# A change to a kernel

A Trainium2 kernel in raw Bass for eight cores. Each change is traced through the code before it is run; then its result is given, and at the end why.

## The inputs

From the reference program:

~~~python
D_MODEL = 2048
BATCH = 16
SEQ = 2048
DEPTH = 1
PLE_DIM = 256
GLA_HEADS = 4
GLA_DK = D_MODEL // 16
GLA_DV = D_MODEL // 8
GLA_RANK = 16
GLA_TAU = 16.0
GLA_CHUNK = 64
SWA_Q_HEADS = 16
SWA_KV_HEADS = 4
SWA_HEAD_DIM = D_MODEL // 32
WINDOW = 128
D_FF = 4 * D_MODEL
EPS = 1e-6
NEG = -1e30
BRANCH_A_WIDTH = GLA_HEADS * GLA_DV
BRANCH_B_WIDTH = SWA_Q_HEADS * SWA_HEAD_DIM
SPLIT_SIZES = [
    GLA_HEADS * GLA_DK,
    GLA_HEADS * GLA_DK,
    GLA_HEADS * GLA_DV,
    GLA_HEADS * GLA_DV,
    GLA_RANK,
    SWA_Q_HEADS * SWA_HEAD_DIM,
    SWA_KV_HEADS * SWA_HEAD_DIM,
    SWA_KV_HEADS * SWA_HEAD_DIM,
    D_MODEL,
    D_MODEL,
]
IN_WIDTH = sum(SPLIT_SIZES)
SPLITS = [int(s) for s in np.cumsum(SPLIT_SIZES)[:-1]]
kernel_name = "hybrid_gla_swa_sink_alibi_block"
def setup_inputs(seed: int = 0) -> dict:
    key = jax.random.key(seed)
    ks = jax.random.split(key, 20)
    f32 = jnp.float32
    def nrm(k, shape, scale):
        return jax.random.normal(k, shape, f32) * scale
    def gain(k, shape):
        return 1.0 + 0.05 * jax.random.normal(k, shape, f32)
    return {
        "x": nrm(ks[0], (BATCH, SEQ, D_MODEL), 1.0),
        "p": nrm(ks[1], (DEPTH, BATCH, SEQ, PLE_DIM), 1.0),
        "norm_mix": gain(ks[2], (DEPTH, D_MODEL)),
        "w_in": nrm(ks[3], (DEPTH, D_MODEL, IN_WIDTH), D_MODEL ** -0.5),
        "w_decay": nrm(ks[4], (DEPTH, GLA_RANK, GLA_HEADS * GLA_DK), GLA_RANK ** -0.5),
        "b_decay": nrm(ks[5], (DEPTH, GLA_HEADS * GLA_DK), 0.1),
        "gla_norm": gain(ks[6], (DEPTH, GLA_DV)),
        "attn_sinks": nrm(ks[7], (DEPTH, SWA_Q_HEADS), 0.5),
        "w_branch_a": nrm(ks[8], (DEPTH, BRANCH_A_WIDTH, D_MODEL), BRANCH_A_WIDTH ** -0.5),
        "w_branch_b": nrm(ks[9], (DEPTH, BRANCH_B_WIDTH, D_MODEL), BRANCH_B_WIDTH ** -0.5),
        "w_out": nrm(ks[10], (DEPTH, D_MODEL, D_MODEL), D_MODEL ** -0.5),
        "norm_mlp": gain(ks[11], (DEPTH, D_MODEL)),
        "w_up": nrm(ks[12], (DEPTH, D_MODEL, D_FF), D_MODEL ** -0.5),
        "w_down": nrm(ks[13], (DEPTH, D_FF, D_MODEL), D_FF ** -0.5),
        "norm_ple": gain(ks[14], (DEPTH, D_MODEL)),
        "w_ple_gate": nrm(ks[15], (DEPTH, D_MODEL, D_MODEL), D_MODEL ** -0.5),
        "w_ple_proj": nrm(ks[16], (DEPTH, PLE_DIM, D_MODEL), PLE_DIM ** -0.5),
        "norm_final": gain(ks[17], (D_MODEL,)),
    }
~~~

## The kernel

This version passes the check below. Parts that the changes do not touch are left out, as marked.

~~~python
import math
import numpy as np
import concourse.bass as bass
import concourse.mybir as mybir
from concourse.bass_utils import run_bass_kernel_spmd
F32 = mybir.dt.float32
I32 = mybir.dt.int32
BF16 = mybir.dt.bfloat16
AF = mybir.ActivationFunctionType
ALU = mybir.AluOpType
AX = mybir.AxisListType
D = 2048
T = 512
EPS = 1e-6
N_CORES = 8
SLOPES = [2.0 ** (-8.0 * (h + 1) / 16.0) for h in range(16)]
INF = float("inf")
C_GAIN, C_SINK, C_GN, C_TRI, C_DIST, C_ID, C_END = 0, 64, 80, 336, 464, 720, 848
A_QT, A_KT, A_VT, A_G2 = 0, 4096, 8192, 16384
A_YAT, A_YBT = 24576, 32768
A_PB0, A_PTB0, A_T = 40960, 45056, 49152
A_ATT_END = 55296
A_XB = 32768
A_STG = A_ATT_END
QUARTER = 1152
NSTG = 5
A_END = A_STG + NSTG * QUARTER * 4
SLAB = 4608
RING = 3
MORE = 2
CONV_TILES = 3
SAME_ENG_WAR = False
def _esz(dt):
    return 2 if dt == BF16 else 4
def _iv(ap):
    pat = ap.ap
    row = pat[0][0]
    off = ap.offset
    lo = off % row if row > 0 else off
    ext = 1
    for s, c in pat[1:]:
        ext += (c - 1) * abs(s)
    e = _esz(ap.dtype)
    name = ap.tensor.name
    if name.startswith("bank"):
        return (name, 0, 2048)
    return (name, lo * e, (lo + ext) * e)
def _fsz(ap):
    n = 1
    for s, c in ap.ap[1:]:
        n *= c
    return n
class _Eng:
    def __init__(self, name, sem):
        self.name = name
        self.sem = sem
        self.count = 0
        self.waited = {}
        self.ops = []
        self.t = 0.0
class Sched:
    def __init__(self, nc):
        self.nc = nc
        self.eng = {}
        for n in ("pe", "act", "dve", "pool", "sp"):
            self.eng[n] = _Eng(n, nc.alloc_semaphore("prog_" + n))
        self.segs = {}
        self.tok_t = {}
        self.dma_t = 0.0
    def _split(self, key, x):
        L = self.segs.setdefault(key, [])
        for i, s in enumerate(L):
            if s[0] < x < s[1]:
                L.insert(i + 1, [x, s[1], s[2], dict(s[3])])
                s[1] = x
                return
    def _cover(self, key, lo, hi):
        self._split(key, lo)
        self._split(key, hi)
        return [s for s in self.segs.setdefault(key, []) if s[0] >= lo and s[1] <= hi]
# ... lines 81 to 96 left out
    def _commit(self, tok, reads, writes):
# ... lines 98 to 102 left out
        for (key, lo, hi) in writes:
            L = self.segs.setdefault(key, [])
# ... lines 105 to 109 left out
    def _fill(self, key, lo, hi, w, rtok):
        L = self.segs.setdefault(key, [])
# ... lines 112 to 124 left out
    def _waits(self, e, toks):
        need = {}
        for (sem, v), kind in toks:
# ... lines 128 to 133 left out
        for sem, v in need.items():
            if e.waited.get(sem, 0) < v:
                e.waited[sem] = v
                out.append((sem, v))
        return out
    def _when(self, e, toks):
        t = 0.0
        for tok, kind in toks:
            x = self.tok_t.get(tok, 0.0)
            if tok[0] is not e.sem:
                x += 0.12
            elif e.name == "pe":
                continue
            if x > t:
                t = x
        return t
    def ready(self, en, reads=(), writes=()):
        e = self.eng[en]
        return self._when(e, self._deps([_iv(a) for a in reads], [_iv(a) for a in writes]))
    def op(self, en, fn, reads=(), writes=(), signal=True, extra=(), cost=0.1):
        e = self.eng[en]
        r = [_iv(a) for a in reads]
        w = [_iv(a) for a in writes]
        toks = self._deps(r, w) + [(t, "w") for t in extra]
        waits = self._waits(e, toks)
        tok = (e.sem, e.count + 1)
        if signal:
            e.count += 1
        e.pending = not signal
        e.t = max(e.t, self._when(e, toks)) + cost
        self.tok_t[tok] = e.t + (0.12 if en == "pe" else 0.0)
        e.ops.append((waits, fn, (e.sem, 1) if signal else None))
        self._commit(tok, r, w)
        return tok
    def dma(self, en, out, in_, dsem, nbytes, sb_reads=(), sb_writes=(), extra=()):
        e = self.eng[en]
        r = [_iv(a) for a in sb_reads]
        w = [_iv(a) for a in sb_writes]
        toks = self._deps(r, w) + [(t, "w") for t in extra]
        if dsem[1] > 0:
            toks.append(((dsem[0], dsem[1]), "w"))
        waits = self._waits(e, toks)
        dsem[1] += 16
        tok = (dsem[0], dsem[1])
        e.t = max(e.t, self._when(e, toks)) + 0.06
        self.dma_t = max(self.dma_t, e.t) + nbytes / 330e3
        self.tok_t[tok] = self.dma_t + 2.0
        kw = {"max_dma_last_dim": 8192} if en == "pool" else {}
        e.ops.append((waits, (lambda g, o=out, i=in_: g.dma_start(out=o, in_=i, **kw)), (dsem[0], 16)))
        self._commit(tok, r, w)
        return tok
    def wait_only(self, en, toks):
        e = self.eng[en]
        waits = self._waits(e, [(t, "w") for t in toks])
        if waits:
            e.ops.append((waits, None, None))
    def emit(self, en, g):
        for waits, fn, inc in self.eng[en].ops:
            for sem, v in waits:
                g.wait_ge(sem, v)
            if fn is None:
                continue
            ins = fn(g)
            if inc is not None:
                ins.then_inc(inc[0], inc[1])
def _slab_plan():
    P = []
    def simple(name, w, c0, kc=16, ncols=256, r0=0):
        P.append((name, [(w, r0, kc, c0, ncols, 0, ncols)]))
    for j in range(2):
        simple("gq%d" % j, "w_in", 256 * j)
    for j in range(2):
        simple("gk%d" % j, "w_in", 512 + 256 * j)
    for j in range(4):
        simple("gv%d" % j, "w_in", 1024 + 256 * j)
    for j in range(4):
        simple("gr%d" % j, "w_in", 2048 + 256 * j)
    for i in range(4):
        pcs = []
        for cc in range(2):
            c = 2 * i + cc
            ha = c if c < 4 else 8 + (c - 4)
            hb = ha + 4
            pcs.append(("w_in", 0, 16, 3088 + 64 * ha, 64, 128 * cc, 256))
            pcs.append(("w_in", 0, 16, 3088 + 64 * hb, 64, 128 * cc + 64, 256))
        P.append(("sq%d" % i, pcs))
    simple("sk", "w_in", 4112)
    simple("sv", "w_in", 4368)
    for br, gcol in (("a", 4624), ("b", 6672)):
        for j in range(4):
            simple("g%s%d" % (br, 2 * j), "w_in", gcol + 512 * j)
            simple("g%s%d" % (br, 2 * j + 1), "w_in", gcol + 512 * j + 256)
            simple("%s%d" % (br, j), "w_branch_" + br, 512 * j, kc=8, ncols=512)
    for j in range(8):
        simple("wo%d" % j, "w_out", 256 * j)
    for q in range(4):
        for j in range(8):
            simple("up%d_%d" % (q, j), "w_up", 2048 * q + 256 * j)
        for j in range(8):
            simple("dn%d_%d" % (q, j), "w_down", 256 * j, r0=16 * q)
    for j in range(8):
        P.append(("pg%d" % j, [("w_ple_gate", 0, 16, 256 * j, 256, 0, 256),
                               ("w_ple_proj", 0, 2, 256 * j, 256, 4096, 256)]))
    return P
def _slab_len(pcs):
    return max(off - off % rl + kc * rl for (_, _, kc, _, _, off, rl) in pcs)
def pack_slabs(w):
    plan = _slab_plan()
    wf = np.zeros((len(plan), 128, SLAB), np.float32)
    for s, (name, pcs) in enumerate(plan):
        for (wn, r0, kc, c0, n, off, rl) in pcs:
            base = off - off % rl
            dv = wf[s][:, base:base + kc * rl].reshape(128, kc, rl)
            src = w[wn].reshape(-1, 128, w[wn].shape[1])
            dv[:, :, off % rl:off % rl + n] = src[r0:r0 + kc, :, c0:c0 + n].transpose(1, 0, 2)
    return wf
nc_sched_holder = []
def build(n_seq=2, seq_len=2048):
    NTOK = n_seq * seq_len
    NT = NTOK // T
    TPS = seq_len // T
    nc = bass.Bass("TRN2", target_bir_lowering=False)
    plan = _slab_plan()
    NS = len(plan)
    slab_n = [_slab_len(p[1]) for p in plan]
    x_d = nc.dram_tensor("x", [NT, 128, 16, T], F32, kind="ExternalInput").ap()
    p_d = nc.dram_tensor("p", [NT, 128, 2, T], F32, kind="ExternalInput").ap()
    cst_d = nc.dram_tensor("cst", [128, C_END], F32, kind="ExternalInput").ap()
    wdx_d = nc.dram_tensor("wdx", [17, 512], F32, kind="ExternalInput").ap()
    wgz_f = nc.dram_tensor("wgz_f", [128, 256], F32, kind="ExternalInput").ap()
    wf = nc.dram_tensor("wf", [NS, 128, SLAB], F32, kind="ExternalInput").ap()
    out_d = nc.dram_tensor("out", [NT, 128, 16, T], F32, kind="ExternalOutput").ap()
    wsc = nc.dram_tensor("wsc", [NS, 128, SLAB], BF16).ap()
    S = Sched(nc)
    pe, act_e, dve_e = S.eng["pe"], S.eng["act"], S.eng["dve"]
    A = nc.alloc_sbuf_tensor
    hT = A("hT", [128, 16, T], F32)
    U = [A("u%d" % i, [128, 16, T], BF16) for i in range(2)]
    ring = A("ring", [128, RING, SLAB], BF16)
    cst = A("cst_sb", [128, C_END], F32)
    smask = A("smask", [128, T], BF16)
    identb = A("identb", [128, 128], BF16)
    onesb = A("onesb", [128, 128], BF16)
    wdec = A("wdec", [32, 512], BF16)
    wgz = A("wgz", [128, 16, 16], BF16)
    Sst = A("Sst", [128, 4, 256], F32)
    Sbf = A("Sbf", [128, 4, 256], BF16)
    pT = A("pT", [128, 2, T], BF16)
    sqf = A("sqf", [128, 2, T], F32)
    acc = A("acc", [128, T], F32)
    accb = A("accb", [128, T], BF16)
    rB = A("rB", [128, 2, T], F32)
    fA = A("fA", [128, 4, T], F32)
    st = A("stats", [128, 256], F32)
    skx = A("skx", [128, 2, 640], BF16)
    svx = A("svx", [128, 5, 256], BF16)
    gzx = A("gzx", [32, T], BF16)
    arena = A("arena", [128, A_END // 2], BF16)
    banks = [nc.alloc_psum_tensor("bank%d" % i, [128, 512], F32) for i in range(8)]
    def view(base, off, nbytes, dt, pat=None, **kw):
        flat = base[:] if len(base.shape) == 2 else base[:].rearrange("p a b -> p (a b)")
        if base.dtype != BF16:
            flat = flat.bitcast(BF16)
        a = flat[:, off // 2:(off + nbytes) // 2]
        if dt != BF16:
            a = a.bitcast(dt)
        if pat:
            a = a.rearrange(pat, **kw)
        return a
    def av(off, nbytes, dt, pat=None, **kw):
        return view(arena, off, nbytes, dt, pat, **kw)
    qT = av(A_QT, 4096, BF16, "p (a b) -> p a b", a=4)
    kT = av(A_KT, 4096, BF16, "p (a b) -> p a b", a=4)
    vt = av(A_VT, 8192, BF16, "p (a b) -> p a b", a=4)
    G2 = av(A_G2, 8192, BF16, "p (a b) -> p a b", a=4)
    yaT = av(A_YAT, 8192, BF16, "p (a b) -> p a b", a=8)
    ybT = av(A_YBT, 8192, BF16, "p (a b) -> p a b", a=8)
    mgT = av(A_VT, 16384, BF16, "p (a b) -> p a b", a=16)
    Tt = [av(A_T + 2048 * i, 2048, F32) for i in range(3)]
    ybn = [av(A_T + 2048 * i, 2048, BF16) for i in range(2)]
    Pb = [av(o, 4096, BF16, "p (a b) -> p a b", a=8) for o in (A_PB0, A_G2)]
    PTb = [av(o, 4096, BF16, "p (a b) -> p a b", a=16) for o in (A_PTB0, A_G2 + 4096)]
    zz1 = av(A_VT, 8192, F32, "p (a b) -> p a b", a=8)
    actb = [av(16384 * i, 16384, BF16, "p (a b) -> p a b", a=16) for i in range(2)]
    xb = av(A_XB, 16384, F32, "p (a b) -> p a b", a=8)
    stg = [av(A_STG + 4 * QUARTER * i, 4 * QUARTER, F32) for i in range(NSTG)]
    ktm = [view(hT, 24576 + 1024 * i, 1024, BF16) for i in range(2)]
    gAT = [view(hT, 26624 + 1024 * i, 1024, BF16, "p (a b) -> p a b", a=4) for i in range(2)]
    yat = [view(hT, 28672 + 2048 * i, 2048, BF16) for i in range(2)]
    sqTs = [view(U[i], 0, 8192, BF16, "p (a b) -> p a b", a=8) for i in range(2)]
    zz0s = [view(U[i], 8192, 8192, F32, "p (a b) -> p a b", a=8) for i in range(2)]
    gains = cst[:, C_GAIN:C_GAIN + 64]
    sinks = cst[:, C_SINK:C_SINK + 16]
    gnb = cst[:, C_GN:C_GN + 256]
    trif = cst[:, C_TRI:C_TRI + 128]
    dist8 = cst[:, C_DIST:C_DIST + 256]
    identf = cst[:, C_ID:C_ID + 128]
    nsink = st[:, 240:256]
    def bcast(ap, n):
        return bass.AP(ap.tensor, ap.offset, [list(ap.ap[0]), [0, n]] + [list(d) for d in ap.ap[1:]])
    def mm(out, lhsT, rhs, start=True, stop=True, signal=True):
        return S.op("pe", lambda g: g.matmul(out, lhsT=lhsT, rhs=rhs, start=start, stop=stop),
                    reads=[lhsT, rhs], writes=[out], signal=signal, cost=max(64, _fsz(rhs)) / 2400.0 + 0.003)
    def tr(out, in_, ident, signal=True):
        return S.op("pe", lambda g: g.transpose(out, in_, ident), reads=[in_, ident], writes=[out], signal=signal,
                    cost=0.06)
    def act(out, in_, func, bias=None, scale=None, accum=None):
        kw = {}
        rd = [in_]
        wr = [out]
        c = (_fsz(in_) + 215) / 1200.0
        if bias is not None:
            kw["bias"] = bias
            if not isinstance(bias, (int, float)):
                rd.append(bias)
                c += 0.09
        if scale is not None:
            kw["scale"] = scale
            if not isinstance(scale, (int, float)):
                rd.append(scale)
                c += 0.09
        if accum is not None:
            kw["accum_out"] = accum
            wr.append(accum)
            c += 0.19
        return S.op("act", lambda g: g.activation(out=out, in_=in_, func=func, **kw), reads=rd, writes=wr, cost=c)
    def copy(eng, out, in_):
        if eng == "act":
            return act(out, in_, AF.Copy)
        n = _fsz(in_)
        if eng == "pool":
            c = n * 1.5e-3 + 0.15
        else:
            c = ((n if in_.tensor.name.startswith("bank") else n / 2) + 150) / 960.0
        return S.op(eng, lambda g: g.tensor_copy(out=out, in_=in_), reads=[in_], writes=[out], cost=c)
    def tt(out, in0, in1, op, eng="dve"):
        n = _fsz(in0)
        c = n * 2.2e-3 + 0.1 if eng == "pool" else (n + 150) / 960.0
        return S.op(eng, lambda g: g.tensor_tensor(out=out, in0=in0, in1=in1, op=op), reads=[in0, in1], writes=[out],
                    cost=c)
    def ts(out, in0, s1, s2, op0, op1=None, eng="dve"):
        rd = [in0] + [s for s in (s1, s2) if s is not None and not isinstance(s, (int, float))]
        c = (_fsz(in0) / 2 + 150) / 960.0
        if op1 is None:
            return S.op(eng, lambda g: g.tensor_scalar(out=out, in0=in0, scalar1=s1, scalar2=None, op0=op0),
                        reads=rd, writes=[out], cost=c)
        return S.op(eng, lambda g: g.tensor_scalar(out=out, in0=in0, scalar1=s1, scalar2=s2, op0=op0, op1=op1),
                    reads=rd, writes=[out], cost=c)
    def stt(out, in0, scalar, in1, op0, op1):
        rd = [in0, in1] + ([] if isinstance(scalar, (int, float)) else [scalar])
        return S.op("dve", lambda g: g.scalar_tensor_tensor(out=out, in0=in0, scalar=scalar, in1=in1, op0=op0, op1=op1),
                    reads=rd, writes=[out], cost=(_fsz(in0) + 160) / 960.0)
    def memset(ap, v, eng="dve"):
        return S.op(eng, lambda g: g.memset(ap, v), writes=[ap], cost=0.5)
    rot = {}
    def rotate(name, items):
        i = rot.get(name, 0)
        rot[name] = i + 1
        return items[i % len(items)]
    def dbank():
        return rotate("d", banks[0:4])
    def abank():
        return rotate("a", banks[4:8])
    def tmp():
        return rotate("f", [fA[:, i, :] for i in range(4)])
    def evac(out, in_):
        copy("act" if act_e.t <= dve_e.t else "dve", out, in_)
    streams = []
    background = []
    def poll():
        for s in list(streams):
            n = 0
            while s in streams and n < 2 and s[1]() <= pe.t + 0.2:
                advance(s)
                n += 1
    def advance(s):
        try:
            s[1] = next(s[0])
        except StopIteration:
            streams.remove(s)
    def spawn(gen):
        s = [gen, lambda: 0.0]
        streams.append(s)
        return s
    def drain(which=None):
        while True:
            live = [s for s in streams if which is None or s in which]
            if not live:
                return
            t, i = min((s[1](), i) for i, s in enumerate(live))
            assert t < INF
            advance(live[i])
    def after(reads=(), writes=(), cond=None):
        return lambda: INF if cond is not None and not cond() else S.ready("pe", reads, writes)
    def bg_step(n=1):
        for _ in range(n):
            while background:
                try:
                    next(background[0])
                    break
                except StopIteration:
                    background.pop(0)
    def sem(name):
        return [nc.alloc_semaphore(name), 0]
    xsem = [sem("xld%d" % i) for i in range(4)]
    osem = [sem("ost%d" % i) for i in range(4)]
    psem = sem("pld")
    S.dma("sp", cst[:], cst_d[:, :], sem("cld"), 128 * C_END * 4, sb_writes=[cst[:]])
    for g in range(4):
        dst = hT[:, 4 * g:4 * g + 4, :]
        S.dma("sp", dst, x_d[0][:, 4 * g:4 * g + 4, :], xsem[g], 1 << 20, sb_writes=[dst])
    S.dma("sp", fA[0:17, 0, :], wdx_d[:, :], sem("cld2"), 34816, sb_writes=[fA[0:17, 0, :]])
    S.dma("pool", wgz[:], wgz_f.rearrange("p (kc c) -> p kc c", kc=16), sem("gzl"), 131072, sb_writes=[wgz[:]])
    memset(onesb[:], 1.0)
    memset(smask[:], 1.0)
    memset(smask[:].rearrange("p (c i) -> p c i", c=4)[:, :, 0:1], 0.0)
    memset(gzx[:], 1.0)
    copy("dve", identb[:], identf)
    ts(nsink, sinks, -1.0, None, ALU.mult)
    rot["f"] = 1
    slots = [ring[:, i, :] for i in range(RING)]
    slots += [av(A_STG + 2 * SLAB * i, 2 * SLAB, BF16) for i in range(MORE)]
    rsem = [sem("ring%d" % i) for i in range(RING + MORE)]
    ssem = [sem("stg%d" % i) for i in range(NSTG)]
    wsem = [sem("wb%d" % i) for i in range(RING)]
    slab_ready = [()] * NS
    convq = []
    ld = {"n": 0, "stg": 0}
    total = NT * NS
    free = list(range(RING))
    more = list(range(RING, RING + MORE))
    slot = {}
    def convert(i, q0, q1, sb):
        dst = slots[slot[i]][:, q0:q1]
        src = stg[sb][:, 0:q1 - q0]
        en = min(("dve", "act", "pool"), key=lambda n: S.eng[n].t + {"dve": 0.75, "act": 1.15, "pool": 1.9}[n])
        copy(en, dst, src)
    def write_back(i):
        s = i % NS
        src = slots[slot[i]][:, 0:slab_n[s]]
        slab_ready[s] = (S.dma("sp", wsc[s][:, 0:slab_n[s]], src, wsem[slot[i]], 256 * slab_n[s], sb_reads=[src]),)
    def issue_slab():
        i = ld["n"]
# ... lines 477 to 480 left out
        if t <= back:
            for q0 in range(0, n, QUARTER):
# ... lines 483 to 486 left out
                if len(convq) >= NSTG:
                    flush_conv(len(convq) - NSTG + 1)
                S.dma("sp", dst, wf[s][:, q0:q1], ssem[sb], 512 * (q1 - q0), sb_writes=[dst])
                convq.append((i, lambda a=(i, q0, q1, sb): convert(*a)))
        else:
            dst = slots[slot[i]][:, 0:n]
            S.dma("sp", dst, wsc[s][:, 0:n], rsem[slot[i]], 256 * n, sb_writes=[dst], extra=slab_ready[s])
    def flush_conv(n):
        while n > 0 and convq:
            convq.pop(0)[1]()
            n -= 1
    use = {"n": 0, "mm": 0}
    def next_slab(expect):
        i = use["n"]
        use["n"] += 1
        assert plan[i % NS][0] == expect, (plan[i % NS][0], expect)
        while convq and convq[0][0] <= i:
            flush_conv(1)
        if i // NS == i % NS % CONV_TILES and NT > i // NS + 1:
            write_back(i)
        if i > 0:
            free.append(slot[i - 1])
        if more and ld["n"] >= CONV_TILES * NS and not convq:
            free.extend(more)
            del more[:]
        while free and ld["n"] < total:
            issue_slab()
        return slots[slot[i]]
    def sl3(sl, kc, n):
        return sl[:, 0:kc * n].rearrange("p (k c) -> p k c", k=kc)
    for _ in range(RING - 1):
        issue_slab()
    later = []
    def flush_later(all_=False, n=None):
        while later and (all_ or (n is not None and later[0][0] <= n) or later[0][1]() <= pe.t - 0.3):
            later.pop(0)[2]()
    def tick():
        use["mm"] += 1
        if use["mm"] % 6 == 0:
            if convq and convq[0][0] <= use["n"]:
                flush_conv(1)
            flush_later()
        if use["mm"] % 4 == 0:
            poll()
    def dense_b(pb, sl, kc, c0, rhs):
        for k in range(kc):
            mm(pb[:, :], lhsT=sl[:, k, c0:c0 + 128], rhs=rhs[:, k, :], start=(k == 0), stop=(k == kc - 1),
               signal=(k == kc - 1))
            tick()
        return pb
    def dense_a(pb, sl, u, m, half):
        for k in range(16):
            mm(pb[:, half * 256:(half + 1) * 256], lhsT=u[:, k, m * 128:(m + 1) * 128], rhs=sl[:, k, :],
               start=(k == 0), stop=(k == 15), signal=(k == 15))
            if k % 2:
                tick()
    def sq_add(k, src, eng="pool"):
        if k == 0:
            act(acc[:], src, AF.Square)
            return
        s = sqf[:, k % 2, :]
        act(s, src, AF.Square)
        tt(accb[:] if k == 15 else acc[:], acc[:], s, ALU.add, eng=eng)
    def rms(r):
        pb = abank()
        mm(pb[:, :], lhsT=onesb[:], rhs=accb[:])
        act(r, pb[:, :], AF.Ln, bias=EPS, scale=1.0 / D)
        act(r, r, AF.Exp, scale=-0.5)
    def gain(n, k):
        return gains[:, 16 * n + k:16 * n + k + 1]
    def mix_norm_bg(t):
        u = U[t % 2]
        for half in range(2):
            for i in range(2):
                dst = xb[:, 4 * i:4 * i + 4, :]
                while S.ready("sp", [], [dst]) > pe.t - 0.3:
                    yield
                c = 8 * half + 4 * i
                S.dma("sp", dst, x_d[t][:, c:c + 4, :], xsem[c // 4], 1 << 20, sb_writes=[dst])
                yield
            for k in range(8):
# ... lines 568 to 574 left out
        for k in range(8):
            stt(u[:, 8 + k, :], xb[:, k, :], gain(0, 8 + k), r, ALU.mult, ALU.mult)
            yield
        for i in range(2):
            dst = xb[:, 4 * i:4 * i + 4, :]
            while S.ready("sp", [], [dst]) > pe.t - 0.3:
                yield
            S.dma("sp", dst, x_d[t][:, 4 * i:4 * i + 4, :], xsem[i], 1 << 20, sb_writes=[dst])
            yield
        for k in range(8):
            stt(u[:, k, :], xb[:, k, :], gain(0, k), r, ALU.mult, ALU.mult)
            yield
    def load_p(t):
        S.dma("pool", pT[:], p_d[t], psem, 1 << 19, sb_writes=[pT[:]])
    def final_norm(t):
        yield after([accb[:]], [])
        r = rB[:, 1, :]
        rms(r)
        for k in (12, 13, 14, 15, 0, 1, 2, 3, 4, 5, 6, 7, 8, 9, 10, 11):
            yield lambda: S.ready("dve", [r, hT[:, k, :]], [])
            stt(hT[:, k, :], hT[:, k, :], gain(3, k), r, ALU.mult, ALU.mult)
            if k % 4 == 3:
                src = hT[:, k - 3:k + 1, :]
                later.append((0, lambda src=src: S.ready("sp", [src]), lambda src=src, k=k: S.dma(
                    "sp", out_d[t][:, k - 3:k + 1, :], src, osem[k // 4], 1 << 20, sb_reads=[src])))
    def decay_gen():
        pz = None
        for h in range(4):
            pz = abank()
            yield after([gzx[:]], [pz[:, :]])
            mm(pz[:, :], lhsT=wdec[0:17, h * 128:(h + 1) * 128], rhs=gzx[0:17, :])
            a, b, c = Tt
            act(a, pz[:, :], AF.Exp, scale=-1.0)
            act(b, a, AF.Ln, bias=1.0)
            yield lambda: S.ready("dve", [b], [c])
            S.op("dve", lambda g: g.tensor_tensor_scan(out=c, data0=smask[:], data1=b, initial=0.0, op0=ALU.mult,
                                                       op1=ALU.add),
                 reads=[smask[:], b], writes=[c], cost=1.2)
            yield lambda: S.ready("act", [c], [a])
            act(a, c, AF.Exp, scale=-1.0 / 16.0)
            act(b, c, AF.Exp, scale=1.0 / 16.0)
            yield lambda: S.ready("dve", [b], [qT])
            stt(qT[:, h, :], qT[:, h, :], 128.0 ** -0.5, a, ALU.mult, ALU.mult)
            tt(kT[:, h, :], kT[:, h, :], b, ALU.mult)
            copy("dve", st[:, 16 * h:16 * h + 4], a.rearrange("p (c i) -> p c i", c=4)[:, :, 127])
        decay_done[0] = True
    decay_done = [False]
    state_done = [0]
    y_done = [0]
    def gla_gen(m):
        tk = slice(m * 128, (m + 1) * 128)
        b = m % 2
        pk = abank()
        pkb = pk[:, 0:256].bitcast(BF16)
        yield after([kT[:, :, tk]], [pk[:, :], ktm[b]], lambda: decay_done[0])
        for h in range(4):
            tr(pkb[:, h * 128:(h + 1) * 128], kT[:, h, tk], identb[:], signal=(h == 3))
        evac(ktm[b], pkb)
        pa = abank()
        yield after([kT[:, :, tk], qT[:, :, tk]], [pa[:, :], gAT[b]])
        for h in range(4):
            mm(pa[:, h * 128:(h + 1) * 128], lhsT=kT[:, h, tk], rhs=qT[:, h, tk], signal=(h == 3))
        tt(gAT[b], pa[:, :].rearrange("p (a b) -> p a b", a=4), bcast(trif, 4), ALU.mult)
        yield after([gAT[b], Sbf[:], vt[:, m, :], ktm[b]], [], lambda: state_done[0] == m)
        po = [abank(), abank()]
        pd = [abank(), abank()]
        yield after([gAT[b], Sbf[:], vt[:, m, :], ktm[b]], [po[0][:, :], po[1][:, :]])
        for h in range(4):
            o = po[h // 2][:, (h % 2) * 256:(h % 2 + 1) * 256]
            mm(o, lhsT=gAT[b][:, h, :], rhs=vt[:, m, h * 256:(h + 1) * 256], start=True, stop=False, signal=False)
            mm(o, lhsT=qT[:, h, tk], rhs=Sbf[:, h, :], start=False, stop=True, signal=(h % 2 == 1))
        for h in range(4):
            mm(pd[h // 2][:, (h % 2) * 256:(h % 2 + 1) * 256], lhsT=ktm[b][:, h * 128:(h + 1) * 128],
               rhs=vt[:, m, h * 256:(h + 1) * 256], signal=(h % 2 == 1))
        for i2 in range(2):
            tt(Sst[:, 2 * i2:2 * i2 + 2, :], Sst[:, 2 * i2:2 * i2 + 2, :],
               pd[i2][:, :].rearrange("p (a b) -> p a b", a=2), ALU.add)
        for h in range(4):
            ts(Sst[:, h, :], Sst[:, h, :], st[:, 16 * h + m:16 * h + m + 1], None, ALU.mult)
        copy("act", Sbf[:], Sst[:])
        state_done[0] = m + 1
        x = st[:, 64:68]
        y = st[:, 68:72]
        w = st[:, 72:76]
        ssq = st[:, 76:80]
        for h in range(4):
            o = po[h // 2][:, (h % 2) * 256:(h % 2 + 1) * 256]
            act(Tt[2][:, 256 * (h % 2):256 * (h % 2) + 256], o, AF.Square, accum=ssq[:, h:h + 1])
        ts(x, ssq, 1.0 / 256.0, EPS, ALU.mult, ALU.add)
        ts(w.bitcast(I32), x.bitcast(I32), 1, None, ALU.logical_shift_right)
        ts(y.bitcast(I32), w.bitcast(I32), -1.0, float(0x5f3759df), ALU.mult, ALU.add)
        for it in range(3):
            s = 0.5 if it == 2 else 1.0
# ... lines 668 to 681 left out
    def swa_gen(u, first, sqT, zz):
# ... lines 683 to 711 left out
        for i2 in range(2):
# ... lines 713 to 717 left out
            for j in range(4):
                jj = 4 * i2 + j
                for hh in halves:
                    cnt += 1
                    tr(ppb[:, (2 * j + hh) * 128:(2 * j + hh + 1) * 128], Pb[b][:, jj, hh * 128:(hh + 1) * 128],
                       identb[:], signal=(cnt == n_tr))
            dst = PTb[b][:, 8 * i2:8 * i2 + 8, :]
            if k0:
                evac(dst.rearrange("p (j h) q -> p j h q", h=2)[:, :, 1, :],
                     ppb.rearrange("p (j h q) -> p j h q", j=4, h=2)[:, :, 1, :])
            else:
                evac(dst, ppb.rearrange("p (a b) -> p a b", a=8))
        tt(st[:, so + 40:so + 48], st[:, so + 24:so + 32], st[:, so + 32:so + 40], ALU.add)
        S.op("dve", lambda g, o=st[:, so + 48:so + 56], i=st[:, so + 40:so + 48]: g.reciprocal(out=o, in_=i),
             reads=[st[:, so + 40:so + 48]], writes=[st[:, so + 48:so + 56]], cost=0.2)
        py = abank()
        yield after([PTb[b]], [py[:, :]], lambda: yb_tr[0] >= m - 1)
        for jj in range(8):
            kv = 2 * kvp + jj // 4
            o = py[:, jj * 64:(jj + 1) * 64]
            for ii, hh in enumerate(halves):
                mm(o, lhsT=PTb[b][:, 2 * jj + hh, :], rhs=svx[:, m + hh, kv * 64:(kv + 1) * 64],
                   start=(ii == 0), stop=(ii == len(halves) - 1), signal=(ii == len(halves) - 1 and jj == 7))
        yb_ = ybn[m % 2]
        tt(yb_[:, 8 * kvp * 64:(8 * kvp + 8) * 64].rearrange("p (a b) -> p a b", a=8),
           py[:, :].rearrange("p (a b) -> p a b", a=8),
           st[:, so + 48:so + 56].unsqueeze(2).broadcast_to([128, 8, 64]), ALU.mult)
        if kvp == 1:
            pt_ = abank()
            ptb = pt_[:, :].bitcast(BF16)
            yield after([yb_], [pt_[:, :]], lambda: yb_half[0] > m)
            for c in range(8):
                tr(ptb[:, c * 128:(c + 1) * 128], yb_[:, c * 128:(c + 1) * 128], identb[:], signal=(c == 7))
            evac(ybT[:, :, tk], ptb.rearrange("p (a b) -> p a b", a=8))
            yb_tr[0] = m + 1
        else:
            yb_half[0] = m + 1
    yb_tr = [0]
    yb_half = [0]
    def chain(gens, width):
        def lane(i):
            for g in gens[i::width]:
                yield from g
        return [spawn(lane(i)) for i in range(width)]
    for k in range(16):
        s = fA[:, 1 + k % 2, :].bitcast(BF16)[:, 0:T]
        act(s, hT[:, k, :], AF.Square)
        mm(banks[7][:, :], lhsT=onesb[:], rhs=s, start=(k == 0), stop=(k == 15))
    act(rB[:, 0, :], banks[7][:, :], AF.Ln, bias=EPS, scale=1.0 / D)
    act(rB[:, 0, :], rB[:, 0, :], AF.Exp, scale=-0.5)
    for k in range(16):
        stt(U[0][:, k, :], hT[:, k, :], gain(0, k), rB[:, 0, :], ALU.mult, ALU.mult)
    copy("dve", wdec[0:17, :], fA[0:17, 0, :])
    for t in range(NT):
        first = (t % TPS == 0)
        u = U[t % 2]
        sqT = sqTs[1 - t % 2]
        zz = [zz0s[1 - t % 2], zz1]
        fin = [spawn(final_norm(t - 1))] if t > 0 else []
        load_p(t)
        if first:
            memset(Sst[:], 0.0)
            memset(Sbf[:], 0.0)
        if t == 0:
            s0 = sl3(next_slab("gq0"), 16, 256)
            s1 = sl3(next_slab("gq1"), 16, 256)
            pbs = [dbank() for _ in range(4)]
            for k in range(16):
                for c in range(4):
                    mm(pbs[c][:, :], lhsT=(s0 if c < 2 else s1)[:, k, 128 * (c % 2):128 * (c % 2) + 128], rhs=u[:, k, :],
                       start=(k == 0), stop=(k == 15), signal=(k == 15))
                    tick()
            for c in range(4):
                evac(qT[:, c, :], pbs[c][:, :])
        else:
            for j in range(2):
                sl = sl3(next_slab("gq%d" % j), 16, 256)
                for c in range(2):
                    evac(qT[:, 2 * j + c, :], dense_b(dbank(), sl, 16, 128 * c, u)[:, :])
        pb = dbank()
        for k in range(16):
            mm(pb[0:16, :], lhsT=wgz[:, k, :], rhs=u[:, k, :], start=(k == 0), stop=(k == 15), signal=(k == 15))
        evac(gzx[0:16, :], pb[0:16, :])
        for j in range(2):
            sl = sl3(next_slab("gk%d" % j), 16, 256)
            for c in range(2):
                evac(kT[:, 2 * j + c, :], dense_b(dbank(), sl, 16, 128 * c, u)[:, :])
        decay_done[0] = False
        state_done[0] = 0
        y_done[0] = 0
        spawn(decay_gen())
        for j in range(4):
            sl = sl3(next_slab("gv%d" % j), 16, 256)
            for mp in range(2):
                pb = dbank()
                for hf in range(2):
                    dense_a(pb, sl, u, 2 * mp + hf, hf)
                evac(vt[:, 2 * mp:2 * mp + 2, 256 * j:256 * (j + 1)], pb[:, :].rearrange("p (a b) -> p a b", a=2))
        for j in range(4):
            sl = sl3(next_slab("gr%d" % j), 16, 256)
            for mp in range(2):
                pb = dbank()
                for hf in range(2):
                    dense_a(pb, sl, u, 2 * mp + hf, hf)
                f = tmp()
                act(f, pb[:, :], AF.Tanh, scale=0.5)
                stt(f, f, 1.0, pb[:, :], ALU.add, ALU.mult)
                tt(G2[:, 2 * mp:2 * mp + 2, 256 * j:256 * (j + 1)], f.rearrange("p (a b) -> p a b", a=2), bcast(gnb, 2),
                   ALU.mult)
        drain(fin)
        flush_later(True)
        gla = chain([gla_gen(m) for m in range(4)], 2)
        if not first:
            copy("dve", skx[:, :, 0:128], skx[:, :, 512:640])
            copy("dve", svx[:, 0, :], svx[:, 4, :])
        for i in range(4):
            sl = sl3(next_slab("sq%d" % i), 16, 256)
            for c in range(2):
                evac(sqT[:, 2 * i + c, :], dense_b(dbank(), sl, 16, 128 * c, u)[:, :])
        sl = sl3(next_slab("sk"), 16, 256)
        for c in range(2):
            evac(skx[:, c, 128:640], dense_b(dbank(), sl, 16, 128 * c, u)[:, :])
        sl = sl3(next_slab("sv"), 16, 256)
        for mp in range(2):
            pb = dbank()
            for hf in range(2):
                dense_a(pb, sl, u, 2 * mp + hf, hf)
            evac(svx[:, 1 + 2 * mp:3 + 2 * mp, :], pb[:, :].rearrange("p (a b) -> p a b", a=2))
        yb_tr[0] = yb_half[0] = 0
        swa = chain([swa_gen(i, first, sqT, zz) for i in range(8)], 2)
        for br in range(2):
            yT = (yaT, ybT)[br]
            for j in range(4):
                gs = []
                for half in range(2):
                    sg = sl3(next_slab("g%s%d" % ("ab"[br], 2 * j + half)), 16, 256)
                    for c in range(2):
                        pg = dense_b(dbank(), sg, 16, 128 * c, u)
                        f = tmp()
                        act(f, pg[:, :], AF.Tanh, scale=0.5)
                        gs.append(f)
                if j == 0:
# ... lines 860 to 873 left out
                                "sp", dst, x_d[t][:, fi - 3:fi + 1, :], xsem[fi // 4], 1 << 20, sb_writes=[dst])))
# ... lines 875 to 886 left out
        for q in range(4):
            ab = actb[q % 2]
            held = []
            def up_out(k, pb):
                f = tmp()
                stt(f, pb[:, :], 0.0, r, ALU.max, ALU.mult)
                act(ab[:, k, :], f, AF.Square)
# ... lines 894 to 906 left out
            for j in range(8):
                sl = sl3(next_slab("dn%d_%d" % (q, j)), 16, 256)
                for c in range(2):
                    f = 2 * j + c
                    pb = dense_b(dbank(), sl, 16, 128 * c, ab)
                    tt(hT[:, f, :], pb[:, :], hT[:, f, :], ALU.add)
                    if q == 3:
                        ts(u[:, f, :], hT[:, f, :], gain(2, f), None, ALU.mult)
                        sq_add(f, hT[:, f, :])
                    else:
# ... lines 917 to 920 left out
        def ple_out(f, pg, pp):
            z = tmp()
            tt(z, pg[:, :], r, ALU.mult)
            act(z, z, AF.Tanh, scale=0.5)
            stt(z, z, 1.0, pp[:, :], ALU.add, ALU.mult)
            stt(hT[:, f, :], z, 0.5, hT[:, f, :], ALU.mult, ALU.add)
            sq_add(f, hT[:, f, :])
        for j in range(8):
# ... lines 929 to 945 left out
    flush_later(True)
    S.wait_only("sp", [(o_[0], o_[1]) for o_ in osem])
    for en in ("pe", "act", "dve", "pool"):
        assert not getattr(S.eng[en], "pending", False), en
    nc_sched_holder.clear()
    nc_sched_holder.append(S)
    with nc.Block() as block:
        @block.sync
        def _(g):
            S.emit("sp", g)
        @block.gpsimd
        def _(g):
            S.emit("pool", g)
        @block.tensor
        def _(g):
            S.emit("pe", g)
        @block.scalar
        def _(g):
            S.emit("act", g)
        @block.vector
        def _(g):
            S.emit("dve", g)
    return nc
def make_consts(norm_mix, norm_mlp, norm_ple, norm_final, attn_sinks, gla_norm):
    c = np.zeros((128, C_END), np.float32)
    for n, g in enumerate((norm_mix, norm_mlp, norm_ple, norm_final)):
        c[:, C_GAIN + 16 * n:C_GAIN + 16 * (n + 1)] = np.asarray(g, np.float32).reshape(16, 128).T
    c[:, C_SINK:C_SINK + 16] = np.asarray(attn_sinks, np.float32).reshape(1, 16)
    c[:, C_GN:C_GN + 256] = np.asarray(gla_norm, np.float32).reshape(1, 256)
    c[:, C_ID:C_ID + 128] = np.eye(128, dtype=np.float32)
    tri = (np.arange(128)[:, None] <= np.arange(128)[None, :]).astype(np.float32)
    c[:, C_TRI:C_TRI + 128] = tri
    i = np.arange(128)[:, None]
    j = np.arange(256)[None, :]
    dist = i + 128 - j
    ok = (dist >= 0) & (dist < 128)
    c[:, C_DIST:C_DIST + 256] = np.where(ok, 8.0 * dist, 1e9).astype(np.float32)
    return c
def to_tiles(a):
    n, d = a.shape
    return np.ascontiguousarray(a.reshape(n // T, T, d // 128, 128).transpose(0, 3, 2, 1))
def from_tiles(a):
    nt, _, kc, _ = a.shape
    return a.transpose(0, 3, 2, 1).reshape(nt * T, kc * 128)
_NC_CACHE = {}
def kernel(x, p, norm_mix, w_in, w_decay, b_decay, gla_norm, attn_sinks, w_branch_a, w_branch_b,
           w_out, norm_mlp, w_up, w_down, norm_ple, w_ple_gate, w_ple_proj, norm_final):
    x = np.asarray(x, np.float32)
    B, SEQ, _ = x.shape
    n_cores = N_CORES
    per = B // n_cores
    key = (per, SEQ)
    if key not in _NC_CACHE:
        _NC_CACHE[key] = build(n_seq=per, seq_len=SEQ)
    nc = _NC_CACHE[key]
    cst = make_consts(np.asarray(norm_mix)[0], np.asarray(norm_mlp)[0], np.asarray(norm_ple)[0],
                      np.asarray(norm_final), np.asarray(attn_sinks)[0], np.asarray(gla_norm)[0])
    wdx = np.concatenate([np.asarray(w_decay, np.float32)[0], np.asarray(b_decay, np.float32)[0][None, :]], axis=0)
    wts = {
        "w_in": np.asarray(w_in, np.float32)[0],
        "w_branch_a": np.asarray(w_branch_a, np.float32)[0],
        "w_branch_b": np.asarray(w_branch_b, np.float32)[0],
        "w_out": np.asarray(w_out, np.float32)[0],
        "w_up": np.asarray(w_up, np.float32)[0],
        "w_down": np.asarray(w_down, np.float32)[0],
        "w_ple_gate": np.asarray(w_ple_gate, np.float32)[0],
        "w_ple_proj": np.asarray(w_ple_proj, np.float32)[0],
    }
    wf = pack_slabs(wts)
    wgz_f = np.ascontiguousarray(wts["w_in"].reshape(16, 128, -1)[:, :, 3072:3088].transpose(1, 0, 2).reshape(128, 256))
    pp = np.asarray(p, np.float32)[0]
    in_maps = []
    for c in range(n_cores):
        in_maps.append({
            "x": to_tiles(x[c * per:(c + 1) * per].reshape(per * SEQ, D)),
            "p": to_tiles(pp[c * per:(c + 1) * per].reshape(per * SEQ, 256)),
            "cst": cst, "wdx": wdx, "wf": wf, "wgz_f": wgz_f})
    res = run_bass_kernel_spmd(nc, in_maps, core_ids=list(range(n_cores)))
    out = np.concatenate([from_tiles(np.asarray(r["out"])).reshape(per, SEQ, D) for r in res.results], axis=0)
    return out.astype(np.float32)
~~~

## The check

Each version is built for the chip and then run in the instruction-level simulator with its race detector on. The run must end, and the outputs must be finite and agree with the reference within bounds. A version can fail by a data race, a semaphore race, a deadlock, NaN or inf, wrong values, a read of memory that it has not written, or a refusal by the build. The simulator fills memory that was never written with NaN and refuses most reads of bytes that still belong to an earlier tile.

## Change 1, to the kernel above

~~~diff
--- before.py
+++ after.py
@@ -15,7 +15,7 @@
 N_CORES = 8
 SLOPES = [2.0 ** (-8.0 * (h + 1) / 16.0) for h in range(16)]
 INF = float("inf")
-C_GAIN, C_SINK, C_GN, C_TRI, C_DIST, C_ID, C_END = 0, 64, 80, 336, 464, 720, 848
+C_GAIN, C_SINK, C_GN, C_TRI, C_DIST, C_ID, C_BD, C_END = 0, 64, 80, 336, 464, 720, 848, 852
 A_QT, A_KT, A_VT, A_G2 = 0, 4096, 8192, 16384
 A_YAT, A_YBT = 24576, 32768
 A_PB0, A_PTB0, A_T = 40960, 45056, 49152
@@ -252,14 +252,14 @@
     NTOK = n_seq * seq_len
     NT = NTOK // T
     TPS = seq_len // T
-    nc = bass.Bass("TRN2", target_bir_lowering=False)
+    nc = bass.Bass("TRN2", target_bir_lowering=False, dynamic_dma_scratch_size=8192)
     plan = _slab_plan()
     NS = len(plan)
     slab_n = [_slab_len(p[1]) for p in plan]
     x_d = nc.dram_tensor("x", [NT, 128, 16, T], F32, kind="ExternalInput").ap()
     p_d = nc.dram_tensor("p", [NT, 128, 2, T], F32, kind="ExternalInput").ap()
     cst_d = nc.dram_tensor("cst", [128, C_END], F32, kind="ExternalInput").ap()
-    wdx_d = nc.dram_tensor("wdx", [17, 512], F32, kind="ExternalInput").ap()
+    wdx_d = nc.dram_tensor("wdx", [128, 512], F32, kind="ExternalInput").ap()
     wgz_f = nc.dram_tensor("wgz_f", [128, 256], F32, kind="ExternalInput").ap()
     wf = nc.dram_tensor("wf", [NS, 128, SLAB], F32, kind="ExternalInput").ap()
     out_d = nc.dram_tensor("out", [NT, 128, 16, T], F32, kind="ExternalOutput").ap()
@@ -274,8 +274,8 @@
     smask = A("smask", [128, T], BF16)
     identb = A("identb", [128, 128], BF16)
     onesb = A("onesb", [128, 128], BF16)
-    wdec = A("wdec", [32, 512], BF16)
-    wgz = A("wgz", [128, 16, 16], BF16)
+    wdec = A("wdec", [128, 512], BF16)
+    wgz = A("wgz", [128, 16, 32], BF16)
     Sst = A("Sst", [128, 4, 256], F32)
     Sbf = A("Sbf", [128, 4, 256], BF16)
     pT = A("pT", [128, 2, T], BF16)
@@ -287,7 +287,7 @@
     st = A("stats", [128, 256], F32)
     skx = A("skx", [128, 2, 640], BF16)
     svx = A("svx", [128, 5, 256], BF16)
-    gzx = A("gzx", [32, T], BF16)
+    gzx = A("gzx", [128, T], BF16)
     arena = A("arena", [128, A_END // 2], BF16)
     banks = [nc.alloc_psum_tensor("bank%d" % i, [128, 512], F32) for i in range(8)]
     def view(base, off, nbytes, dt, pat=None, **kw):
@@ -329,6 +329,7 @@
     dist8 = cst[:, C_DIST:C_DIST + 256]
     identf = cst[:, C_ID:C_ID + 128]
     nsink = st[:, 240:256]
+    nbd = st[:, 236:240]
     def bcast(ap, n):
         return bass.AP(ap.tensor, ap.offset, [list(ap.ap[0]), [0, n]] + [list(d) for d in ap.ap[1:]])
     def mm(out, lhsT, rhs, start=True, stop=True, signal=True):
@@ -442,12 +443,14 @@
     for g in range(4):
         dst = hT[:, 4 * g:4 * g + 4, :]
         S.dma("sp", dst, x_d[0][:, 4 * g:4 * g + 4, :], xsem[g], 1 << 20, sb_writes=[dst])
-    S.dma("sp", fA[0:17, 0, :], wdx_d[:, :], sem("cld2"), 34816, sb_writes=[fA[0:17, 0, :]])
-    S.dma("pool", wgz[:], wgz_f.rearrange("p (kc c) -> p kc c", kc=16), sem("gzl"), 131072, sb_writes=[wgz[:]])
+    S.dma("sp", fA[:, 0, :], wdx_d[:, :], sem("cld2"), 262144, sb_writes=[fA[:, 0, :]])
+    memset(wgz[:], 0.0)
+    S.dma("pool", wgz[:, :, 0:16], wgz_f.rearrange("p (kc c) -> p kc c", kc=16), sem("gzl"), 131072,
+          sb_writes=[wgz[:]])
     memset(onesb[:], 1.0)
     memset(smask[:], 1.0)
     memset(smask[:].rearrange("p (c i) -> p c i", c=4)[:, :, 0:1], 0.0)
-    memset(gzx[:], 1.0)
+    ts(nbd, cst[:, C_BD:C_BD + 4], -1.0, None, ALU.mult)
     copy("dve", identb[:], identf)
     ts(nsink, sinks, -1.0, None, ALU.mult)
     rot["f"] = 1
@@ -602,9 +605,9 @@
         for h in range(4):
             pz = abank()
             yield after([gzx[:]], [pz[:, :]])
-            mm(pz[:, :], lhsT=wdec[0:17, h * 128:(h + 1) * 128], rhs=gzx[0:17, :])
+            mm(pz[:, :], lhsT=wdec[:, h * 128:(h + 1) * 128], rhs=gzx[:])
             a, b, c = Tt
-            act(a, pz[:, :], AF.Exp, scale=-1.0)
+            act(a, pz[:, :], AF.Exp, bias=nbd[:, h:h + 1], scale=-1.0)
             act(b, a, AF.Ln, bias=1.0)
             yield lambda: S.ready("dve", [b], [c])
             S.op("dve", lambda g: g.tensor_tensor_scan(out=c, data0=smask[:], data1=b, initial=0.0, op0=ALU.mult,
@@ -767,7 +770,7 @@
     act(rB[:, 0, :], rB[:, 0, :], AF.Exp, scale=-0.5)
     for k in range(16):
         stt(U[0][:, k, :], hT[:, k, :], gain(0, k), rB[:, 0, :], ALU.mult, ALU.mult)
-    copy("dve", wdec[0:17, :], fA[0:17, 0, :])
+    copy("dve", wdec[:], fA[:, 0, :])
     for t in range(NT):
         first = (t % TPS == 0)
         u = U[t % 2]
@@ -796,8 +799,9 @@
                     evac(qT[:, 2 * j + c, :], dense_b(dbank(), sl, 16, 128 * c, u)[:, :])
         pb = dbank()
         for k in range(16):
-            mm(pb[0:16, :], lhsT=wgz[:, k, :], rhs=u[:, k, :], start=(k == 0), stop=(k == 15), signal=(k == 15))
-        evac(gzx[0:16, :], pb[0:16, :])
+            q = 32 * (k % 4)
+            mm(pb[q:q + 32, :], lhsT=wgz[:, k, :], rhs=u[:, k, :], start=(k < 4), stop=(k >= 12), signal=(k == 15))
+        evac(gzx[:], pb[:, :])
         for j in range(2):
             sl = sl3(next_slab("gk%d" % j), 16, 256)
             for c in range(2):
@@ -966,13 +970,14 @@
         def _(g):
             S.emit("dve", g)
     return nc
-def make_consts(norm_mix, norm_mlp, norm_ple, norm_final, attn_sinks, gla_norm):
+def make_consts(norm_mix, norm_mlp, norm_ple, norm_final, attn_sinks, gla_norm, b_decay):
     c = np.zeros((128, C_END), np.float32)
     for n, g in enumerate((norm_mix, norm_mlp, norm_ple, norm_final)):
         c[:, C_GAIN + 16 * n:C_GAIN + 16 * (n + 1)] = np.asarray(g, np.float32).reshape(16, 128).T
     c[:, C_SINK:C_SINK + 16] = np.asarray(attn_sinks, np.float32).reshape(1, 16)
     c[:, C_GN:C_GN + 256] = np.asarray(gla_norm, np.float32).reshape(1, 256)
     c[:, C_ID:C_ID + 128] = np.eye(128, dtype=np.float32)
+    c[:, C_BD:C_BD + 4] = np.asarray(b_decay, np.float32).reshape(4, 128).T
     tri = (np.arange(128)[:, None] <= np.arange(128)[None, :]).astype(np.float32)
     c[:, C_TRI:C_TRI + 128] = tri
     i = np.arange(128)[:, None]
@@ -999,8 +1004,10 @@
         _NC_CACHE[key] = build(n_seq=per, seq_len=SEQ)
     nc = _NC_CACHE[key]
     cst = make_consts(np.asarray(norm_mix)[0], np.asarray(norm_mlp)[0], np.asarray(norm_ple)[0],
-                      np.asarray(norm_final), np.asarray(attn_sinks)[0], np.asarray(gla_norm)[0])
-    wdx = np.concatenate([np.asarray(w_decay, np.float32)[0], np.asarray(b_decay, np.float32)[0][None, :]], axis=0)
+                      np.asarray(norm_final), np.asarray(attn_sinks)[0], np.asarray(gla_norm)[0], np.asarray(b_decay)[0])
+    wdx = np.zeros((4, 32, 512), np.float32)
+    wdx[:, 0:16, :] = np.asarray(w_decay, np.float32)[0]
+    wdx = wdx.reshape(128, 512)
     wts = {
         "w_in": np.asarray(w_in, np.float32)[0],
         "w_branch_a": np.asarray(w_branch_a, np.float32)[0],
~~~

### Trace

1. The diff in order.
   - C_BD is inserted at 848 and C_END becomes 852.
   - The `bass.Bass` call gets `dynamic_dma_scratch_size=8192`.
   - `wdx_d` goes from [17, 512] to [128, 512].
   - `wdec` and `gzx` go from 32 to 128 partitions, and `wgz` goes from [128,16,16] to [128,16,32].
   - `nbd` is added as `st[:, 236:240]`.
   - The prologue loads 128 rows into `fA[:, 0, :]`, memsets `wgz`, loads by DMA into `wgz[:, :, 0:16]`, drops the `gzx` memset and adds a `ts` into `nbd`.
   - `decay_gen` uses K=128 and a bias AP.
   - `wdec` is copied whole.
   - The gz projection goes to four 32-partition strips of one bank, followed by a full evacuation.
   - `make_consts` and `wdx` change on the host.

2. Space. Do the larger tensors fit?
   - Per partition in bytes: hT 32768, U 32768, ring 27648, cst 3408, smask 1024, identb 256, onesb 256, wdec 1024, wgz 1024, Sst 4096, Sbf 2048, pT 2048, sqf 4096, acc 2048, accb 1024, rB 4096, fA 8192, st 1024, skx 2560, svx 2560, gzx 1024.
   - The arena is 55296 + 5*4608 = 78336. The sum is 213328.
   - The old sum is 528 less, 212800, against 212992 left by the 16 KiB scratch in the Trainium skill's SBUF page. The new sum would exceed that by 336.
   - With the scratch at 8192 the limit is 229376 - 8192 = 221184, which leaves 7856 bytes. `wdec` and `gzx` do not grow, since fewer partitions already reserved the same bytes.

3. Scratch. Is 8 KiB enough for the pool DMAs?
   - The `wgz` load now has 128 * 16 = 2048 destination runs of 16 elements. At 16 B a descriptor that is 32768 B per side, or 128 plus one per engine.
   - The Trainium skill's DMA page puts each ring over 16 partitions, and 16 * 8192 = 131072 B. The load fits even if half of that belongs to each side.
   - `load_p` writes 1024 contiguous elements per partition, so it needs few descriptors. The page does not give the builder's exact partitioning of the scratch, so a small doubt stays.

4. `wgz` writes. Can the DVE memset land after the DMA?
   - `memset(wgz[:], 0.0)` is recorded first. The DMA names `sb_writes=[wgz[:]]`, which covers the whole tensor, so the memset's write token on `prog_dve` goes through `_deps` and `_waits` to the pool queue. Their bodies are partly left out.
   - The DMA's destination is [128,16,16] with row step 32 and its source is [128,16,16], so the shapes agree. The fp32 to bf16 cast is issued from Pool, where it is legal.
   - Columns 0..15 of each k hold weights and columns 16..31 hold zeros. The matmul reads `wgz[:, k, :]`, inside the interval committed by the DMA, so it waits on `gzl` at 16.

5. The four strips. Does one strip's start destroy another's sum?
   - k=0: q=0, start. k=1: q=32, start. k=2: q=64, start. k=3: q=96, start.
   - k=4: q=0, start False, accumulates. k=7: q=96. k=12..15: q=0, 32, 64, 96 with stop, and k=15 signals.
   - Each output is `pb[q:q+32, :]` with M=32 and N=512, one 2 KiB bank. The Trainium skill's PSUM page says `first_mm` clears the bank times the quadrants written, and that groups in different quadrants are independent. The four open groups therefore keep their bits.
   - Start partitions 0, 32, 64 and 96 are legal column tiles. The contraction stays at 128 rows, so there are no different row tiles writing one bank. The remaining risk is that the builder derives column tile 96 in a way not printed.

6. Completion. Only k=15 increments `prog_pe`. Could strips 0..2 be unfinished when it fires?
   - The tensor page states that matmuls complete in program order, even across tiles. The one increment therefore covers all 16. The evacuation depends on the whole bank, because `_iv` returns (name, 0, 2048) for banks. The last recorded write is k=15's, so the wait is on its count.
   - No `tick()` runs between the 16 matmuls, so no generator puts an instruction in the middle.

7. `gzx`. The memset to 1.0 is gone; does anything still need the ones row?
   - `evac(gzx[:], pb[:, :])` writes all 128 partitions by 512, and each PSUM partition was written by its strip. Partitions 16..31 of each quadrant are zero through the zero columns.
   - The only read is in `decay_gen`, spawned after the evacuation. For t+1 the evacuation's WAR against the previous decay matmuls is tracked on `gzx`.

8. The algebra of decay. `wdx` as (4, 32, 512) puts w_decay in rows 0..15 of each 32-row group and zeros in 16..31.
   - Row 32*g + r of `gzx` is partial sum g of channel r, over k = g, g+4, g+8, g+12. Contracting over 128 rows gives the sum over g and r of partial times w_decay[r], which is the full projection.
   - Partials are rounded to bf16 separately, an error of the same size as one rounding before.

9. The bias. Formerly a = exp(-(z + b)). Now a = exp(-1.0*z + nbd), with nbd = -b.
   - `reshape(4, 128).T` puts b[128h + p] at partition p, column h. `pz` for head h has partition p equal to channel 128h + p, so `nbd[:, h:h + 1]` matches.
   - It is a [128,1] fp32 SBUF operand, legal on ScalarE, and `act` adds it to `rd`, so ACT waits for the DVE `ts`. That `ts` reads `cst` columns 848..851, filled by the `cld` DMA of the full C_END width.

10. Do other users overwrite `st[:, 236:240]`?
    - Printed uses are 16*h..16*h+3 up to 52, 64..80 in `gla_gen`, and so+24..so+56 in `swa_gen`. The value of `so` is in left-out lines. `nsink` begins at 240 and stays clear of `nbd`. Two buffers of 56 or more columns after 80 would end well below 236, but the offset is not shown, so this is not fully closed.

11. `wdec`. The DMA fills all of `fA[:, 0, :]` on 128 partitions, and the copy reads exactly those bytes.
    - The prologue squares use fA slots 1 and 2, and `rot["f"] = 1` makes the first `tmp()` slot 1. Slot 0 is next taken only after the copy is recorded, with its read tracked. On the host the arrays have shapes [128, 512] and [128, 852], matching the declarations, and `make_consts` receives the seventh argument.

12. Weighing. No certain fault emerges. The riskiest new access is the interleaved accumulation into four quadrants of one bank; it is closed by `start=(k < 4)` with `q = 32 * (k % 4)`, one start per quadrant. Residual doubt lies in the hidden `so` offset and in the builder's handling of tile 96 and of the smaller scratch. The forecast is a pass.

Verdict before the run: it passes the check (chance of passing: 82 in 100).

### Result

The version passed the check. It also gave the right result on a Trainium2 chip.

## Why change 1 passed

A near version was refused by the build:

~~~text
AssertionError: ran out of SBUF while allocating tensor arena (dt.bfloat16[128, 39168]); need 78336B, have 77824B (base=151520, top=229344)
  line 1004, in kernel: _NC_CACHE[key] = build(n_seq=per, seq_len=SEQ)
  line 291, in build: arena = A("arena", [128, A_END // 2], BF16)
~~~

From that version to this one:

~~~diff
--- before.py
+++ after.py
@@ -253,5 +253,5 @@
     NT = NTOK // T
     TPS = seq_len // T
-    nc = bass.Bass("TRN2", target_bir_lowering=False)
+    nc = bass.Bass("TRN2", target_bir_lowering=False, dynamic_dma_scratch_size=8192)
     plan = _slab_plan()
     NS = len(plan)
~~~

The tightest place is the space for `arena`, allocated last. The near version keeps the default scratch and is refused: `need 78336B, have 77824B`, 512 bytes short. The growth comes from `wgz`, [128, 16, 32] instead of [128, 16, 16], which is 512 bytes more per partition, and from `C_END` going from 848 to 852, 16 bytes more. `wdec` adds nothing, since the language already reserves its bytes on all partitions.

The one line that differs, `dynamic_dma_scratch_size=8192`, halves the 16 KiB carveout. The base should then fall from 151520 to about 143328, leaving 86016 bytes for the same arena, about 7680 spare. The pass confirms the fit; the exact base is not printed.

The other risk is four open accumulation groups in one bank. `q = 32 * (k % 4)` with `start=(k < 4)` gives each 32-partition quadrant exactly one start, at k = 0, 1, 2 and 3. The Trainium skill's PSUM page says a start clears the written-bits only in the bank and quadrants it writes, so no strip loses its partial sum. The deciding rule for space comes from the message; for the strips, from that page. The strips passed in the simulator and on the chip.

The trace in hindsight. Step 2 decided the space and step 5 the strips. Step 2 has inexact totals: "The new sum would exceed that by 336" is 512 by the message, and "leaves 7856 bytes" is about 7680. Its printed tensors do sum to 213328, but the message's top is 229344, 32 below 229376, and its base holds 144 bytes beyond those tensors and a 16384-byte scratch; 32 + 144 makes up the 176. The direction of the finding stands. Step 10 rested on the left-out `so` lines, step 3 on the scratch layout, and step 4 on `_deps` and `_waits`, partly left out. The result settles the doubts on tile 96, the smaller scratch for this load, and overlap with `nbd` for the check's inputs.

To carry over. When a change widens SBUF tensors in a nearly full kernel, add the bytes per partition and compare them with the limit after the DMA scratch. When it splits an accumulation over 32-partition strips of one bank, check that each quadrant gets exactly one start.
